# A change to a kernel

A Trainium2 kernel in Tile. Each change is traced through the code before it is run; then its result is given, and at the end why.

## The reference

~~~python
import numpy as np
def setup_inputs():
    batch, seq_len, in_dim, out_dim = 16, 2048, 256, 256
    rank = 16
    return {
        "x": np.random.randn(batch, seq_len, in_dim).astype(np.float32),
        "W": np.random.randn(in_dim, out_dim).astype(np.float32) * 0.02,
        "lora_A": np.random.randn(in_dim, rank).astype(np.float32) * 0.02,
        "lora_B": np.random.randn(rank, out_dim).astype(np.float32) * 0.02,
        "lora_E": np.random.randn(rank).astype(np.float32),
        "scale": np.float32(1.0),
    }
def reference(x: np.ndarray, W: np.ndarray, lora_A: np.ndarray, lora_B: np.ndarray,
              lora_E: np.ndarray, scale: float) -> np.ndarray:
    batch, seq_len, in_dim = x.shape
    out_dim = W.shape[1]
    x_flat = x.reshape(-1, in_dim)
    y = x_flat @ W
    lora_out = x_flat @ lora_A
    lora_out = lora_out * lora_E
    lora_out = lora_out @ lora_B
    y = y + scale * lora_out
    return y.reshape(batch, seq_len, out_dim).astype(np.float32)
import numpy as _np_drawn
_drawn = setup_inputs
def setup_inputs():
    _np_drawn.random.seed(8457646)
    return _drawn()
~~~

## The kernel

This version passes the check below.

~~~python
from contextlib import ExitStack
import concourse.bass as bass
import concourse.tile as tile
from concourse import mybir
from concourse._compat import with_exitstack
P = 128
FP32 = mybir.dt.float32
BF16 = mybir.dt.bfloat16
ALU = mybir.AluOpType
ROWS = 64
N_CHUNKS = 4
N_HOMES = 3
ORDER = [
    ("A",),
    ("L", 0, 0, 8),
    ("L", 0, 8, 24),
    ("L", 0, 24, 40),
    ("L", 0, 40, 64),
    ("L", 1, 0, 32),
    ("L", 1, 32, 64),
    ("L", 2, 0, 16),
    ("L", 2, 16, 64),
    ("S", 0, 0, 40),
    ("S", 0, 40, 64),
    ("L", 3, 0, 32),
    ("L", 3, 32, 64),
    ("S", 1, 0, 64),
    ("S", 2, 0, 64),
    ("S", 3, 0, 64),
]
HELD = (2, 16)
HOLDERS = (("S", 0, 0, 40),)
WARM_UP = 2
CG = 4
GPC = ROWS // CG
N_GROUPS = N_CHUNKS * GPC
NS, NX, NT, NY = 2, 2, 2, 2
UNROLL = 4
@with_exitstack
def kernel_body(
    ctx: ExitStack,
    tc: tile.TileContext,
    x: bass.AP,
    W: bass.AP,
    lora_A: bass.AP,
    lora_B: bass.AP,
    lora_E: bass.AP,
    scale: bass.AP,
    out: bass.AP,
):
    nc = tc.nc
    x_flat = x.flatten_outer_dims()
    out_flat = out.flatten_outer_dims()
    N, K = x_flat.shape
    M = out_flat.shape[1]
    R = lora_B.shape[0]
    KT = K // P
    assert N == N_CHUNKS * ROWS * P and K == M and KT == 2
    x_chunks = x_flat.rearrange("(c p b) k -> c p b k", p=P, b=ROWS)
    y_chunks = out_flat.rearrange("(c p b) m -> c p b m", p=P, b=ROWS)
    sbuf, psum, sem = nc.alloc_sbuf_tensor, nc.alloc_psum_tensor, tc.alloc_semaphore
    homes = [sbuf(f"home{h}", [P, ROWS, K], FP32) for h in range(N_HOMES)]
    stage = [sbuf(f"stage{i}", [P, CG, K], BF16) for i in range(NS)]
    xt = [sbuf(f"xt{i}", [P, CG, P * KT], BF16) for i in range(NX)]
    ident = sbuf("ident", [P, P], FP32)
    w_sb = sbuf("w_sb", [P, KT, M], FP32)
    a_sb = sbuf("a_sb", [P, KT, R], FP32)
    b_sb = sbuf("b_sb", [R, M], FP32)
    e_sb = sbuf("e_sb", [R, 1], FP32)
    ate = sbuf("ate", [R, KT, P], FP32)
    weff = sbuf("weff", [P, KT, M], BF16)
    psum_xt = [psum(f"psum_xt{i}", [P, CG, P], FP32) for i in range(NT)]
    psum_y = [psum(f"psum_y{i}", [P, CG, M], FP32) for i in range(NY)]
    loaded = {op: sem(f"loaded_{op[1]}_{op[2]}") for op in ORDER if op[0] == "L"}
    set_up_loaded = {n: sem(f"loaded_{n}") for n in ("w", "a", "b", "e")}
    waited = {
        op
        for op in ORDER
        if op[0] == "S" and (op in HOLDERS or op[1] < N_CHUNKS - N_HOMES)
    }
    stored = {op: sem(f"stored_{op[1]}_{op[2]}") for op in ORDER if op in waited}
    stored_rest = nc.alloc_semaphore("stored_rest")
    n_rest = sum(op[0] == "S" and op not in waited for op in ORDER)
    ends = sorted((c * ROWS + e) // CG - 1 for kind, c, s, e in (op for op in ORDER if op[0] == "S"))
    s_ident = sem("ident_made")
    s_pe_set_up = sem("pe_set_up")
    s_ate = sem("ate_made")
    s_stage = [sem(f"staged{i}") for i in range(UNROLL)]
    s_turned = sem("turned")
    s_xt = [sem(f"xt_made{i}") for i in range(UNROLL)]
    s_y = sem("multiplied")
    s_free = [sem(f"y_free{i}") for i in range(UNROLL)]
    s_done = sem("rows_done")
    def home(c):
        return homes[c % N_HOMES]
    sync, gpsimd, scalar, vector, tensor = nc.sync, nc.gpsimd, nc.scalar, nc.vector, nc.tensor
    opening = []
    def ahead_of_entry_barrier(nc):
        blocks = nc.main_func.blocks
        for name in opening:
            block = next(b for b in blocks if any(i.name == name for i in b.instructions))
            ins = next(i for i in block.instructions if i.name == name)
            assert not ins.sync_info.on_wait
            block.instructions = [i for i in block.instructions if i.name != name]
            first = blocks[0].instructions
            at = next(
                n for n, i in enumerate(first) if i.engine == ins.engine and isinstance(i, mybir.InstDrain)
            )
            blocks[0].instructions = first[:at] + [ins] + first[at:]
    nc.at_finalize(ahead_of_entry_barrier)
    def sync_program():
        for n, op in enumerate(ORDER):
            if op[0] == "A":
                a = lora_A.rearrange("(q t) r -> q t r", t=KT)
                ins = sync.dma_start(out=a_sb[:], in_=a).then_inc(set_up_loaded["a"], 16)
                opening.append(ins.ins.name)
                continue
            kind, c, s, e = op
            at_home = home(c)[:, s:e, :]
            if kind == "L":
                for st in stored:
                    if st[1] == c - N_HOMES and st[2] < e and s < st[3]:
                        sync.wait_ge(stored[st], 16)
                ins = sync.dma_start(out=at_home, in_=x_chunks[c, :, s:e, :]).then_inc(loaded[op], 16)
                if n == 1:
                    opening.append(ins.ins.name)
            else:
                sync.wait_ge(s_done, ends.index((c * ROWS + e) // CG - 1) + 1)
                sync.dma_start(out=y_chunks[c, :, s:e, :], in_=at_home).then_inc(stored.get(op, stored_rest), 16)
    def gpsimd_program():
        gpsimd.memset(ident[:], 0.0).then_inc(s_ident, 1)
        gpsimd.wait_ge(s_ident, 1)
        gpsimd.affine_select(
            out=ident[:],
            in_=ident[:],
            compare_op=ALU.not_equal,
            fill=1.0,
            base=0,
            pattern=[[-1, P]],
            channel_multiplier=1,
        ).then_inc(s_ident, 1)
        for g in range(N_GROUPS):
            c, b = g // GPC, g % GPC * CG
            for op, landed in loaded.items():
                if op[1:3] == (c, b):
                    gpsimd.wait_ge(landed, 16)
            if (c, b) == HELD:
                for op in HOLDERS:
                    gpsimd.wait_ge(stored[op], 16)
            if g >= NS:
                gpsimd.wait_ge(s_turned, g - NS + 1)
            gpsimd.tensor_copy(out=stage[g % NS][:], in_=home(c)[:, b:b + CG, :]).then_inc(s_stage[g % UNROLL], 1)
        gpsimd.wait_ge(s_turned, N_GROUPS - NS + 1)
        gpsimd.drain().then_inc(s_stage[N_GROUPS % UNROLL], 1)
    def scalar_program():
        for name, to, of in (
            ("w", w_sb, W.rearrange("(q t) m -> q t m", t=KT)),
            ("b", b_sb, lora_B),
            ("e", e_sb, lora_E[:, None]),
        ):
            ins = scalar.dma_start(out=to[:], in_=of).then_inc(set_up_loaded[name], 16)
            opening.append(ins.ins.name)
        for g in range(N_GROUPS):
            c, b = g // GPC, g % GPC * CG
            scalar.wait_ge(s_y, g + 1)
            scalar.copy(out=home(c)[:, b:b + CG, :], in_=psum_y[g % NY][:]).then_inc(s_free[(g + NY) % UNROLL], 1)
            if g in ends:
                scalar.drain().then_inc(s_done, 1)
    def vector_program():
        vector.wait_ge(set_up_loaded["e"], 16)
        vector.wait_ge(s_pe_set_up, 1)
        vector.tensor_scalar(
            out=ate[:],
            in0=psum_y[0][:R, :KT, :P],
            scalar1=e_sb[:],
            scalar2=float(scale),
            op0=ALU.mult,
            op1=ALU.mult,
        ).then_inc(s_ate, 1)
        for g in range(N_GROUPS):
            vector.wait_ge(s_turned, g + 1)
            vector.tensor_copy(out=xt[g % NX][:], in_=psum_xt[g % NT][:].bitcast(BF16)).then_inc(s_xt[g % UNROLL], 1)
            if g == 0:
                vector.wait_ge(set_up_loaded["w"], 16)
                vector.wait_ge(s_pe_set_up, 2)
                vector.tensor_add(out=weff[:], in0=w_sb[:], in1=psum_y[1][:, :KT, :]).then_inc(s_free[0], 1)
                vector.drain().then_inc(s_free[1], 1)
    def tensor_program():
        def turn(i, result=None):
            words = stage[i % NS][:].bitcast(FP32)
            staged = s_stage[i % UNROLL]
            for b in range(CG):
                if b == 0:
                    tensor.wait_ge(staged, 1)
                if b == CG - 1 and result is not None:
                    tensor.wait_ge(s_free[result % UNROLL], 1)
                ins = tensor.transpose(psum_xt[i % NT][:, b, :], words[:, b, :], ident[:])
                if b == 0:
                    ins.then_inc(staged, -1)
            ins.then_inc(s_turned, 1)
        def multiply(i):
            turned, free = s_xt[i % UNROLL], s_free[i % UNROLL]
            for b in range(CG):
                for t in range(KT):
                    if b == t == 0:
                        tensor.wait_ge(turned, 1)
                    ins = tensor.matmul(
                        psum_y[i % NY][:, b, :],
                        xt[i % NX][:, b, t::KT],
                        weff[:, t, :],
                        start=(t == 0),
                        stop=(t == KT - 1),
                    )
                    if b == 0:
                        ins.then_inc((turned, free)[t], -1)
            ins.then_inc(s_y, 1)
        tensor.wait_ge(s_ident, 2)
        for i in range(WARM_UP):
            tensor.matmul(psum_y[1][:, :2, :], ident[:], ident[:, None, :].to_broadcast([P, 4, P]), start=True, stop=True)
        tensor.wait_ge(set_up_loaded["a"], 16)
        for t in range(KT):
            ins = tensor.transpose(psum_y[0][:R, t, :P], a_sb[:, t, :], ident[:])
        ins.then_inc(s_pe_set_up, 1)
        turn(0)
        tensor.wait_ge(set_up_loaded["b"], 16)
        tensor.wait_ge(s_ate, 1)
        for t in range(KT):
            ins = tensor.matmul(psum_y[1][:, t, :], ate[:, t, :], b_sb[:], start=True, stop=True)
        ins.then_inc(s_pe_set_up, 1)
        assert N_GROUPS % UNROLL == 0 and all(UNROLL % n == 0 for n in (NS, NX, NT, NY))
        with tensor.Fori(0, N_GROUPS // UNROLL):
            for i in range(UNROLL):
                turn(i + 1, i)
                multiply(i)
    def wait_for_stores(nc):
        nc.sync.wait_ge(stored_rest, 16 * n_rest).then_inc(stored_rest, -16 * n_rest)
    nc.at_finalize(wait_for_stores)
    with tc.tile_critical(no_gpsimd_drain=True):
        sync_program()
        gpsimd_program()
        scalar_program()
        vector_program()
        tensor_program()
_INS = ['x', 'W', 'lora_A', 'lora_B', 'lora_E', 'scale']
_OUTS = [((16, 2048, 256), 'float32')]
_NUMBERS = {'scale': 1.0}
def kernel(**inputs):
    import numpy as _np
    import concourse.bacc as _bacc
    import concourse.tile as _tile
    from concourse import mybir as _mybir
    from concourse.bass_utils import run_bass_kernel_spmd as _run
    nc = _bacc.Bacc("TRN2", target_bir_lowering=False, num_devices=1)
    arrays, args = {}, []
    for name in _INS:
        if name in _NUMBERS:
            args.append(_NUMBERS[name])
            continue
        a = _np.ascontiguousarray(inputs[name])
        if a.dtype.kind in "iu":
            a = a.astype(_np.int64)
        arrays[f"in_{name}_dram"] = a
        args.append(nc.dram_tensor(f"in_{name}_dram", a.shape, _mybir.dt.from_np(a.dtype), kind="ExternalInput").ap())
    for i, (shape, dtype) in enumerate(_OUTS):
        dt = _mybir.dt.from_np(_np.dtype(dtype))
        args.append(nc.dram_tensor(f"out_{i}_dram", shape, dt, kind="ExternalOutput").ap())
    with _tile.TileContext(nc) as tc:
        kernel_body(tc, *args)
    r = _run(nc, [arrays], core_ids=[0])
    got = tuple(r.results[0][f"out_{i}_dram"] for i in range(len(_OUTS)))
    return got[0]
~~~

## The check

Each version is built for the chip and then run in the instruction-level simulator with its race detector on. The run must end, and the outputs must be finite and agree with the reference within bounds. A version can fail by a data race, a semaphore race, a deadlock, NaN or inf, wrong values, a read of memory that it has not written, or a refusal by the build. The simulator fills memory that was never written with NaN and refuses most reads of bytes that still belong to an earlier tile. Tile gives a tile its slot at its first write; tiles of one tag take their slots in the order in which the code first writes them, while other ready work may be reordered; a deadlock over slots is found when the kernel is built.

## Change 1, to the kernel above

~~~diff
--- before.py
+++ after.py
@@ -24,10 +24,12 @@
     ("S", 0, 40, 64),
     ("L", 3, 0, 32),
     ("L", 3, 32, 64),
-    ("S", 1, 0, 64),
+    ("S", 1, 1, 63),
     ("S", 2, 0, 64),
     ("S", 3, 0, 64),
 ]
+SHARED = 1
+MOST = 120
 HELD = (2, 16)
 HOLDERS = (("S", 0, 0, 40),)
 WARM_UP = 2
@@ -79,8 +81,10 @@
         if op[0] == "S" and (op in HOLDERS or op[1] < N_CHUNKS - N_HOMES)
     }
     stored = {op: sem(f"stored_{op[1]}_{op[2]}") for op in ORDER if op in waited}
+    s_shared = sem("shared_done")
+    shared_stored = sem("shared_stored")
     stored_rest = nc.alloc_semaphore("stored_rest")
-    n_rest = sum(op[0] == "S" and op not in waited for op in ORDER)
+    n_rest =  sum(op[0] == "S" and op not in waited for op in ORDER)
     ends = sorted((c * ROWS + e) // CG - 1 for kind, c, s, e in (op for op in ORDER if op[0] == "S"))
     s_ident = sem("ident_made")
     s_pe_set_up = sem("pe_set_up")
@@ -125,8 +129,16 @@
                 if n == 1:
                     opening.append(ins.ins.name)
             else:
+                if c == SHARED:
+                    sync.wait_ge(shared_stored, 4 * 16)
                 sync.wait_ge(s_done, ends.index((c * ROWS + e) // CG - 1) + 1)
                 sync.dma_start(out=y_chunks[c, :, s:e, :], in_=at_home).then_inc(stored.get(op, stored_rest), 16)
+    def first_and_last(p):
+        return lambda rows: rows[p, ::ROWS - 1, :]
+    def middles(n):
+        return lambda rows: rows[:n, 1:4:2, :16]
+    def share(part):
+        gpsimd.dma_start(out=part(y_chunks[SHARED]), in_=part(home(SHARED)[:])).then_inc(shared_stored, 16)
     def gpsimd_program():
         gpsimd.memset(ident[:], 0.0).then_inc(s_ident, 1)
         gpsimd.wait_ge(s_ident, 1)
@@ -145,6 +157,9 @@
                 if op[1:3] == (c, b):
                     gpsimd.wait_ge(landed, 16)
             if (c, b) == HELD:
+                gpsimd.wait_ge(s_shared, 1)
+                for part in (first_and_last(slice(MOST, P)), middles(13), first_and_last(slice(MOST)), middles(12)):
+                    share(part)
                 for op in HOLDERS:
                     gpsimd.wait_ge(stored[op], 16)
             if g >= NS:
@@ -164,6 +179,8 @@
             c, b = g // GPC, g % GPC * CG
             scalar.wait_ge(s_y, g + 1)
             scalar.copy(out=home(c)[:, b:b + CG, :], in_=psum_y[g % NY][:]).then_inc(s_free[(g + NY) % UNROLL], 1)
+            if (c, b + CG) == (SHARED, ROWS):
+                scalar.drain().then_inc(s_shared, 1)
             if g in ends:
                 scalar.drain().then_inc(s_done, 1)
     def vector_program():
~~~

### Trace

**Step 1. The diff, hunk by hunk.**
- ORDER: chunk 1's store changes from rows 0..64 to rows 1..63. This also alters its key and its entry in `ends`. New constants are `SHARED = 1` and `MOST = 120`.
- Semaphores: `s_shared` and `shared_stored` are added. `n_rest` gains only a space.
- sync: before chunk 1's store, a wait for `shared_stored` at 64.
- Helpers: `first_and_last`, `middles` and `share` issue gpsimd DMAs from `homes[1]` to `y_chunks[1]`.
- gpsimd: at (2,16), which is g = 36, a wait on `s_shared`, then four DMAs, ahead of the old wait on the holder's store.
- scalar: after the group with (c, b+CG) = (1, 64), a drain increments `s_shared`.

**Step 2. What `ends` becomes.** The entries are (0+40)//4-1 = 9, 64//4-1 = 15, (64+63)//4-1 = 127//4-1 = 30, 192//4-1 = 47 and 256//4-1 = 63. The list was [9, 15, 31, 47, 63] and is now [9, 15, 30, 47, 63]. All entries are distinct, so `s_done` still reaches 5, and chunk 1's store waits for 3.

Does value 3 now come too early? It follows the copy of g = 30, which fills rows 56..59 of chunk 1. The store reads rows 1..62, so rows 60..62 come from g = 31 and are not covered by `s_done`. The other wait, `sync.wait_ge(shared_stored, 4 * 16)`, has to cover them.

**Step 3. The chain behind that wait.** g = 31 has c = 1 and b = 60, so b+CG = 64 and the condition matches exactly once. `scalar.drain().then_inc(s_shared, 1)` comes after the copy of g = 31. Gpsimd waits for `s_shared` >= 1 before any share. Each share adds 16, and only four shares exist, so 64 means that all four have landed. Copy 31, drain, gpsimd wait, DMAs and sync wait therefore form a chain. Rows 60..62 are ready before the sync store, and the early `s_done` is closed by `shared_stored`.

**Step 4. Can the new gpsimd wait hang?** At g = 36 gpsimd has issued stages 0..35. Stage 35 needed `s_turned` >= 34, i.e. turns 0..33. Copy 31 needs `multiply(31)`, which follows `turn(32, 31)`. That turn uses stage 32, already issued, and the free count from scalar's copy 29 (29+2 = 31). `multiply(31)` needs vector's xt 31, which needs only turn 31. Nothing there needs stage 36, so `s_shared` is reached.

On sync, the first part of chunk 0's store waits for `s_done` 1 at g = 9. `("L", 3, 0, 32)` waits for that store alone. `("L", 3, 32, 64)` also needs `("S", 0, 40, 64)`, whose `s_done` 2 follows g = 15. None of these depends on a share. Sync reaches chunk 1's store after all of them, while gpsimd's holder wait concerns a store that sync issued earlier. There is no cycle.

**Step 5. Counts.** `waited` holds the two stores of chunk 0, so `n_rest` is 3 and the final wait is 48, matching three stores of 16. The four shares increment `shared_stored` only, and its sole wait is for the full total. Two DMAs sharing a semaphore confuse an intermediate wait, but 64 of 64 has no other way to be met.

**Step 6. Shapes and coverage.** `rows[p, ::ROWS - 1, :]` picks rows 0 and 63, two rows of 256 fp32. Partitions 120..127 and 0..119 are disjoint and together make 128. With sync's rows 1..62, all 64 rows are written. `rows[:n, 1:4:2, :16]` picks rows 1 and 3, columns 0..15, giving [13, 2, 16] and [12, 2, 16]. In SBUF the partition stays in dim 0 and the later dims stay inside the 64x256 row. fp32 goes to fp32, with no cast, and gpsimd may issue plain copies. The operands are legal and in bounds.

**Step 7. Reads of home 1.** The shares read `homes[1]` rows 0, 63, 1 and 3 after copy 31. Chunk 4 does not exist, so no later load overwrites `homes[1]`, and scalar goes on to homes 2 and 0. The concurrent accesses are reads only.

**Step 8. Overlap of DRAM writes.** The middles write rows 1 and 3 of chunk 1, which sync's store writes as well. Is that pair ordered? Yes: sync waits for all four shares to land before issuing.

Do the shares overlap each other? The first and third touch disjoint partitions, and only rows 0 and 63. The second, `middles(13)`, writes partitions 0..12 of rows 1 and 3, columns 0..15. The fourth, `middles(12)`, writes partitions 0..11 of the same rows and columns. So 12 x 2 x 16 fp32 elements, 1536 bytes of the output, are written by both.

**Step 9. What orders shares two and four?** The loop is `for part in (...): share(part)`, and `share` contains only `dma_start(...).then_inc(shared_stored, 16)`. There is no wait between the calls; gpsimd's next wait is the holder's store, after the fourth. The only relation is issue from one queue. The Trainium skill's DMA page says under "Two DMAs through the same engine are not ordered" that a later descriptor's completion does not guarantee that an earlier one has finished writing, and that nothing orders DMAs across the 16 engines.

By its rule for k, the shares use 8, 13, 15 and 12 engines, barring its SWDGE exception for some direct copies. With the round-robin cursor they start at different engines: starting from 0, the starts are 0, 8, 5 and 4. Partition 0 is then written by engine 0 or so for share two (engines 8..15 and 0..4, first share on the lowest-numbered) and by engine 4 for share four. The same bytes travel through different rings, so even ring order does not relate them.

**Step 10. Do equal values save it?** Both DMAs read the same settled bytes of `homes[1]`, and sync rewrites them later, so the final numbers stay right. Values do not order accesses, and the race detector concerns accesses. This is a write-write overlap in DRAM with no semaphore between.

**Step 11. Weighing.** The early `s_done`, the new gpsimd wait, the counts and the coverage all close. The remaining fault is the pair `middles(13)` and `middles(12)`, present on every schedule because no wait separates them. The outputs would be finite and correct, so the forecast failure is an unordered write pair on the DRAM output. The doubt is whether the detector treats DMAs of one gpsimd queue as ordered.

Verdict before the run: it fails with a data race (chance of passing: 17 in 100).

### Result

The version failed with a data race.

~~~text
RaceCondition: Single-core race (core 0)
WRITE(out_0_dram) without proper synchronization with prior op WRITE(out_0_dram) that updates shared_stored to 32, but this WRITE only waited on shared_stored >= 0. Both are SDMA packets (numbered per (queue, engine) ring, over the whole run, in the order their producers registered them): prior is packets on SWDGE queue 0 (qPoolDynamic) engines 0,1,2,3,4,8,9,10,11,12,13,14,15 (#1 on engine 0); current is packets on SWDGE queue 0 (qPoolDynamic) engines 4,5,6,7,8,9,10,11,12,13,14,15 (#3 on engine 0): the two DMAs spray these bytes over their engines differently (or the simulator does not know wh [cut]
Prior Instruction I-167 :  PL DMACopy out=[dt.float32@out_0_dram_set+2097408:[[16384, 13], [512, 2], [1, 16]]] in=[dt.float32@home1_set+256:[[16384, 13], [512, 2], [1, 16]]] queue=qPoolDynamic mode=Copy oob_is_err=True cce_op=AluOpType.bypass single_packet=False ant_dge_precooked=False  update:S[shared_stored]+=16
Current Instruction I-169 :  PL DMACopy out=[dt.float32@out_0_dram_set+2097408:[[16384, 12], [512, 2], [1, 16]]] in=[dt.float32@home1_set+256:[[16384, 12], [512, 2], [1, 16]]] queue=qPoolDynamic mode=Copy oob_is_err=True cce_op=AluOpType.bypass single_packet=False ant_dge_precooked=False  update:S[shared_stored]+=16
~~~

## Trying a fix

Steps 8 and 9 found this. I-167, 13 partitions, is `middles(13)`, whose increment brings `shared_stored` to 32; I-169, 12 partitions, is `middles(12)`, which waited only for 0. The message is cut. A wait for 48 before the fourth share supplies the order and keeps all four transfers.

~~~diff
--- before.py
+++ after.py
@@ -159,6 +159,8 @@
             if (c, b) == HELD:
                 gpsimd.wait_ge(s_shared, 1)
-                for part in (first_and_last(slice(MOST, P)), middles(13), first_and_last(slice(MOST)), middles(12)):
+                for part in (first_and_last(slice(MOST, P)), middles(13), first_and_last(slice(MOST))):
                     share(part)
+                gpsimd.wait_ge(shared_stored, 3 * 16)
+                share(middles(12))
                 for op in HOLDERS:
                     gpsimd.wait_ge(stored[op], 16)
~~~

Only three shares are issued before the wait, so 48 means that all three have landed, `middles(13)` included. The fourth increment comes after the wait, and sync still needs 64. The three transfers wait for nothing once issued, so gpsimd cannot hang there. The remaining doubt is a hidden fault at rows 60..62, which `s_done` misses; the chain through `s_shared` and `shared_stored` should order them before chunk 1's store. Chance of passing: 90 in 100.

The patched version passed the check.

The pass confirms that the wait for 48 orders `middles(12)` after `middles(13)`, on the simulator; the patched version was not run on a chip. It cures the fault and keeps all four transfers. It adds more order than needed: the fourth share also waits for the first and third, which touch other bytes, so that overlap is given up. No other pair of shares overlaps, so no other place needs mending.

## Why change 1 failed

The deciding rule comes from the Trainium skill's DMA page: issue from one engine or queue does not order a DMA after an earlier one's write; a wait for the earlier completion does. Before the change, a single sync DMA wrote each row of chunk 1 once, so these bytes had no second writer to order.

A chip would not be harmed here: both writes carry the same settled bytes of `homes[1]`, and sync writes them again after all four land (not run).

The trace in hindsight. The forecast before the first run was right. Steps 8 and 9 decided it and hold, engine counts and starting points included: the engine lists in the message fit the round-robin cursor, not the SWDGE exception, at least in the simulator. The fault does not depend on step 9's different rings: a write after an earlier write is not ordered within one ring either. The result settles step 11's doubt for this pair: issue from one gpsimd queue did not order it. The early `s_done` of step 2 is closed by the wait for 64, as step 3 traced, and the patched version keeps both.

To carry over. When DMAs are issued with no wait between them, on one queue or on several, intersect each earlier DMA's destination with every later DMA's destination and source; any overlap needs a wait for the earlier DMA's completion before the later one is issued, whatever engines the two use and even when the values agree.
